# Node features projected by a matrix and summed over edges by destination

A Trainium2 kernel in Tile, and a series of changes to it. Each change is traced through the code, then its result is given.

The kernel counts edges per (source, destination) pair and multiplies those counts with the projected features `features @ w`. Vector and Scalar turn 514 edge columns, in six chunks, into packed fp8 one-hot words `so` and `do` in `mp_ring`, which has two slots per tag, and TensorE accumulates 257 DoubleRow matmuls into the PSUM tile `cpack_ps`. Meanwhile `transposes` and `project` fill `fw_sb` in fp16. The tail unpacks 3-bit counts into `ct_sb`, multiplies four quarters with `fw_sb`, stores them, and compares the sum of the counts with E; if they differ, `general_path` recomputes the result in fp32. The semaphore waits between engines are generated from the recorded reads and writes of each tile.

## The reference

~~~python
import numpy as np
def setup_inputs():
    N, E, D = 512, 65536, 1024
    return {
        "features": np.random.randn(N, D).astype(np.float32),
        "src": np.random.randint(0, N, size=(E,)).astype(np.int64),
        "dst": np.random.randint(0, N, size=(E,)).astype(np.int64),
        "w": np.random.randn(D, D).astype(np.float32),
    }
def reference(features, src, dst, w):
    N, D = features.shape
    src_feat = features[src]
    msg = src_feat @ w
    out = np.zeros((N, D), dtype=np.float32)
    np.add.at(out, dst, msg)
    return out.astype(np.float32)
import numpy as _np_drawn
_drawn = setup_inputs
def setup_inputs():
    _np_drawn.random.seed(125018694)
    return _drawn()
~~~

## The kernel

This version passes the check below.

~~~python
from contextlib import ExitStack
import concourse.bass as bass
import concourse.tile as tile
from concourse import bass_utils, mybir
from concourse._compat import with_exitstack
FP = mybir.dt.float32
FPH = mybir.dt.float16
BF = mybir.dt.bfloat16
I32 = mybir.dt.int32
U32 = mybir.dt.uint32
I16 = mybir.dt.int16
U8 = mybir.dt.uint8
F8 = mybir.dt.float8e5
ALU = mybir.AluOpType
ACTF = mybir.ActivationFunctionType
P = 128
N_NODES = 512
D = 1024
E = 65536
NCOLS = E // P
XCOLS = NCOLS + 2
CHUNKS = [64, 64, 112, 112, 104, 58]
FIRST = 2
CMAX = max(CHUNKS)
LANES = 8
WORD_BITS = (0x1F3 << 9) | 0x1DF
@with_exitstack
def kernel_body(
    ctx: ExitStack,
    tc: tile.TileContext,
    features: bass.AP,
    src: bass.AP,
    dst: bass.AP,
    w: bass.AP,
    out: bass.AP,
):
    nc = tc.nc
    N, Dm = features.shape
    E_ = src.shape[0]
    assert (N, Dm, E_) == (N_NODES, D, E), (N, Dm, E_)
    NS = N // P
    ND = Dm // P
    assert sum(CHUNKS) == XCOLS
    sb = ctx.enter_context(tc.tile_pool(name="mp_sb", bufs=1))
    psum = ctx.enter_context(tc.tile_pool(name="mp_psum", bufs=7, space=bass.MemoryType.PSUM))
    psum1 = ctx.enter_context(tc.tile_pool(name="mp_psum1", bufs=1, space=bass.MemoryType.PSUM))
    ring_ctx = tc.tile_pool(name="mp_ring", bufs=2)
    ring = ring_ctx.__enter__()
    ctx.enter_context(tc.manual_schedule())
    vec, act, pe, pool = nc.vector, nc.scalar, nc.tensor, nc.gpsimd
    src_raw = sb.tile([P, XCOLS, 2], I32, name="src_raw")
    dst_raw = sb.tile([P, XCOLS, 2], I32, name="dst_raw")
    src_v = src.rearrange("(p j) -> p j", p=P).bitcast(I32).rearrange("p (j t) -> p j t", t=2)
    dst_v = dst.rearrange("(p j) -> p j", p=P).bitcast(I32).rearrange("p (j t) -> p j t", t=2)
    starts = [sum(CHUNKS[:t]) for t in range(len(CHUNKS))]
    ca = starts[FIRST]
    nc.sync.dma_start(src_raw[:, 0:ca, :], src_v[:, 0:ca, :])
    nc.sync.dma_start(dst_raw[:, 0:ca, :], dst_v[:, 0:ca, :])
    ident = sb.tile([P, P], FPH, name="ident")
    pool.memset(ident[:], 1.0)
    pool.affine_select(ident[:], ident[:], pattern=[[-1, P]], compare_op=ALU.is_equal,
                       fill=0.0, base=0, channel_multiplier=1)
    f_sb = sb.tile([P, NS, D], FPH, name="f_sb")
    f_v = features.rearrange("(a i j) d -> i a j d", a=32, i=NS, j=4)
    for i in range(NS):
        pool.dma_start(f_sb[:, i, :], f_v[i])
    w_sb = sb.tile([P, ND, D], FPH, name="w_sb")
    w_v = w.rearrange("(m p) d -> p m d", p=P)
    pool.dma_start(w_sb[:, 0:4, 0:512], w_v[:, 0:4, 0:512])
    pool.dma_start(src_raw[:, ca:NCOLS, :], src_v[:, ca:, :])
    pool.dma_start(dst_raw[:, ca:NCOLS, :], dst_v[:, ca:, :])
    pool.dma_start(w_sb[:, 4:8, 0:512], w_v[:, 4:8, 0:512])
    pool.dma_start(w_sb[:, :, 512:D], w_v[:, :, 512:D])
    ones = sb.tile([P, ca], I32, name="ones")
    vec.memset(ones[:], 1)
    vec.memset(src_raw[:, NCOLS:XCOLS, :], -1)
    vec.memset(dst_raw[:, NCOLS:XCOLS, :], 0)
    u_t = sb.tile([P, XCOLS], I32, name="u_t")
    sh_t = sb.tile([P, XCOLS], I32, name="sh_t")
    e_t = sb.tile([P, XCOLS], I32, name="e_t")
    v_t = sb.tile([P, XCOLS], I32, name="v_t")
    vs_t = sb.tile([P, XCOLS], I32, name="vs_t")
    vd_t = sb.tile([P, ca], I32, name="vd_t")
    wi_t = sb.tile([P, XCOLS], I32, name="wi_t")
    dl_t = sb.tile([P, ca], I32, name="dl_t")
    kx_t = sb.tile([P, XCOLS, 4], I32, name="kx_t")
    lx_t = sb.tile([P, ca, 4], I32, name="lx_t")
    dk_t = sb.tile([P, XCOLS], I32, name="dk_t")
    z_t = sb.tile([P, CMAX, 4], I32, name="z_t")
    far_t = sb.tile([P, CMAX, LANES], FP, name="far_t")
    top = sb.tile([P, 1], FP, name="top")
    vec.memset(top[:], 158.0 * 8388608.0)
    bits_t = sb.tile([P, CMAX, LANES], I32, name="bits_t")
    pack_t = sb.tile([P, NCOLS], I32, name="pack_t")
    pair_t = sb.tile([P, NCOLS // 2], I32, name="pair_t")
    m_t = sb.tile([P, NCOLS // 2], I32, name="m_t")
    def codes(a, b):
        s, d = src_raw[:, a:b, 0], dst_raw[:, a:b, 0]
        vec.tensor_scalar(u_t[:, a:b], d, 1, 16, op0=ALU.logical_shift_right, op1=ALU.bitwise_and)
        vec.scalar_tensor_tensor(u_t[:, a:b], s, 12, u_t[:, a:b],
                                 op0=ALU.bitwise_and, op1=ALU.bitwise_or)
        act.activation(v_t[:, a:b], u_t[:, a:b], ACTF.Copy, bias=36.0, scale=3.0)
        vec.tensor_scalar(sh_t[:, a:b], s, 3, 3, op0=ALU.bitwise_and, op1=ALU.logical_shift_left)
        vec.tensor_scalar(e_t[:, a:b], d, 31 if b <= ca else 0x1DF, None, op0=ALU.bitwise_and)
    def values(a, b):
        if b <= ca:
            vec.tensor_tensor(vd_t[:, a:b], ones[:, a:b], e_t[:, a:b],
                              op=ALU.logical_shift_left)
        vec.tensor_tensor(vs_t[:, a:b], v_t[:, a:b], sh_t[:, a:b], op=ALU.logical_shift_left)
    def find_pairs(a, b):
        vec.scalar_tensor_tensor(pack_t[:, a:b], src_raw[:, a:b, 0], 9, dst_raw[:, a:b, 0],
                                 op0=ALU.logical_shift_left, op1=ALU.bitwise_or)
        act.activation(m_t[:, a // 2:b // 2], pack_t[:, a + 1:b:2], ACTF.Copy, bias=262144.0)
        pr = pair_t[:, a // 2:b // 2]
        vec.tensor_tensor(pr, pack_t[:, a:b:2], pack_t[:, a + 1:b:2], op=ALU.bitwise_xor)
        vec.tensor_scalar(pr, pr, WORD_BITS, None, op0=ALU.bitwise_and)
    def part_pairs(a, b):
        odd = vs_t[:, a + 1:b:2]
        vec.scalar_tensor_tensor(odd, pair_t[:, a // 2:b // 2], 0, odd,
                                 op0=ALU.not_equal, op1=ALU.mult)
    def take_out():
        mf = sb.tile([P, 1], FP, name="mf")
        mi = sb.tile([P, 1], I32, name="mi")
        vec.scalar_tensor_tensor(m_t[:], pair_t[:], 0, m_t[:], op0=ALU.is_equal, op1=ALU.mult,
                                 accum_out=mf[:])
        vec.tensor_copy(mi[:], mf[:])
        vec.tensor_scalar(src_raw[:, NCOLS:NCOLS + 1, 0], mi[:], 9, 512,
                          op0=ALU.logical_shift_right, op1=ALU.bitwise_xor)
        vec.tensor_scalar(dst_raw[:, NCOLS:NCOLS + 1, 0], mi[:], 511, None,
                          op0=ALU.bitwise_and)
    def lanes(to, key, x, k):
        act.activation(key, x, ACTF.Copy, bias=-(0.5 - 0.5 ** (k + 1)), scale=0.5 ** k)
        for l in range(0, LANES, 2):
            act.activation(to[:, :, l // 2], key, ACTF.Copy,
                           bias=-float(l + 65536 * (l + 1)), scale=65537.0)
    def s_lanes(a, b):
        lanes(kx_t[:, a:b], wi_t[:, a:b], src_raw[:, a:b, 0], 4)
    def d_lanes(a, b):
        lanes(lx_t[:, a:b], dl_t[:, a:b], dst_raw[:, a:b, 0], 6)
    def d_words(a, b):
        n = b - a
        act.activation(dk_t[:, a:b], e_t[:, a:b], ACTF.Copy, bias=-240.0)
        for l in range(0, LANES, 2):
            act.activation(z_t[:, :n, l // 2], dk_t[:, a:b], ACTF.Copy, scale=-65537.0,
                           bias=(64.0 * l + 31 - 240) * 65537 + 65536 * 65)
        act.activation(far_t[:, :n], z_t[:, :n].bitcast(I16), ACTF.Abs)
        act.activation(bits_t[:, :n], far_t[:, :n], ACTF.Relu, scale=-8388608.0, bias=top[:])
        xo = ring.tile([P, CMAX, LANES], I32, name="xo", tag="xo")
        act.activation(xo[:, :n].bitcast(U32), bits_t[:, :n].bitcast(FP), ACTF.Copy)
        return xo
    cpack_ps = psum1.tile([P, 256], FP, name="cpack_ps", padded_shape=[P, 512])
    def onehots(a, n, xo=None):
        b = a + n
        so = ring.tile([P, CMAX, 32], I32, name="so", tag="so")
        do = ring.tile([P, CMAX, 64], I32, name="do", tag="do")
        if xo is None:
            xo = ring.tile([P, CMAX, LANES], I32, name="xo", tag="xo")
            vec.scalar_tensor_tensor(
                xo[:, :n, :], lx_t[:, a:b].bitcast(I16), 0,
                vd_t[:, a:b].unsqueeze(2).broadcast_to([P, n, LANES]),
                op0=ALU.is_equal, op1=ALU.mult)
        kx = kx_t[:, a:b].bitcast(I16)
        vsb = vs_t[:, a:b].unsqueeze(2).broadcast_to([P, n, LANES])
        for p in range(32 // LANES):
            vec.scalar_tensor_tensor(
                so[:, :n, p * LANES:(p + 1) * LANES], kx, p * LANES, vsb,
                op0=ALU.is_equal, op1=ALU.mult)
        for k in range(8):
            o = do[:, :n, k * LANES:(k + 1) * LANES]
            if k <= 6:
                vec.tensor_scalar(o, xo[:, :n, :], 6 - k, 0x40404040,
                                  op0=ALU.logical_shift_left, op1=ALU.bitwise_and)
            else:
                vec.tensor_scalar(o, xo[:, :n, :], 1, 0x40404040,
                                  op0=ALU.logical_shift_right, op1=ALU.bitwise_and)
        return so, do
    def count(a, n, so, do):
        for c in range(0, n, 2):
            pe.matmul(
                cpack_ps[:],
                so[:, c:c + 2, :].bitcast(F8),
                do[:, c:c + 2, :].bitcast(F8),
                start=(a + c == 0),
                stop=(a + c == XCOLS - 2),
                perf_mode=mybir.MatmulPerfMode.DoubleRow,
                skip_group_check=True,
            )
    def idle(n):
        idle_ps = psum.tile([P, P], FP, name="idle_ps", tag="ps", padded_shape=[P, 512])
        for _ in range(n):
            pe.matmul(idle_ps[:], ident[:], ident[:], start=True, stop=True)
    ft_sb = sb.tile([P, ND, NS, P], FPH, name="ft_sb")
    fw_sb = sb.tile([P, NS, D], FPH, name="fw_sb")
    def transposes():
        for m2 in range(0, ND, 2):
            t_ps = psum.tile([P, 2, NS, P], FPH, name="t_ps", tag="ps")
            for m in range(2):
                for i in range(NS):
                    pe.transpose(t_ps[:, m, i, :], f_sb[:, i, (m2 + m) * P:(m2 + m + 1) * P],
                                 ident[:])
            act.copy(ft_sb[:, m2:m2 + 2], t_ps[:])
    def project(h, groups):
        ps = [psum.tile([P, 512], FP, name="p_ps", tag="ps") for _ in groups]
        for m in range(ND):
            for i, p_ps in zip(groups, ps):
                pe.matmul(p_ps[:], ft_sb[:, m, i, :], w_sb[:, m, h * 512:(h + 1) * 512],
                          start=(m == 0), stop=(m == ND - 1))
        for i, p_ps in zip(groups, ps):
            act.copy(fw_sb[:, i, h * 512:(h + 1) * 512], p_ps[:])
    c0 = CHUNKS[0]
    idle(72)
    codes(0, ca)
    s_lanes(0, c0)
    d_lanes(0, c0)
    find_pairs(0, ca)
    values(0, ca)
    part_pairs(0, ca)
    s_lanes(c0, ca)
    d_lanes(c0, ca)
    transposes()
    so, do = onehots(0, c0)
    count(0, c0, so, do)
    so, do = onehots(c0, ca - c0)
    spans = [(a, a + n) for a, n in zip(starts, CHUNKS)]
    s_lanes(*spans[2])
    find_pairs(ca, NCOLS)
    take_out()
    codes(ca, XCOLS)
    xos = {2: d_words(*spans[2])}
    s_lanes(*spans[3])
    values(ca, XCOLS)
    part_pairs(ca, NCOLS)
    project(0, range(NS))
    xos[3] = d_words(*spans[3])
    count(c0, ca - c0, so, do)
    for i in range(NS):
        if i == 2:
            s_lanes(*spans[4])
        project(1, [i])
    s_lanes(*spans[5])
    for t in range(FIRST, len(CHUNKS)):
        so, do = onehots(starts[t], CHUNKS[t], xos[t])
        if t + 2 < len(CHUNKS):
            xos[t + 2] = d_words(*spans[t + 2])
        count(starts[t], CHUNKS[t], so, do)
    idle(32)
    ring_ctx.__exit__(None, None, None)
    late = ctx.enter_context(tc.tile_pool(name="mp_late", bufs=1))
    cp_i = late.tile([P, 2, P], I32, name="cp_i")
    fld = late.tile([P, 4, NS, P], I32, name="fld")
    ct_sb = late.tile([P, 4, NS, P], FPH, name="ct_sb")
    accs = late.tile([P, 8], FP, name="accs")
    cp_v = cpack_ps.rearrange("p (b h lj) -> p h b lj", b=8, h=2)
    quarters = [(0, 0), (1, 0), (0, 1), (1, 1)]
    for q, (jd, lh) in enumerate(quarters):
        if jd == 0:
            vec.tensor_scalar(cp_i[:, lh].rearrange("p (b lj) -> p b lj", b=8), cp_v[:, lh],
                              32.0, None, op0=ALU.mult)
        for i in range(NS):
            vec.tensor_scalar(fld[:, q, i, :].rearrange("p (lj b) -> p lj b", b=8),
                              cp_i[:, lh].rearrange("p (b lj) -> p lj b", b=8),
                              3 * (i + 4 * jd), 7,
                              op0=ALU.logical_shift_right, op1=ALU.bitwise_and)
        act.activation(ct_sb[:, q], fld[:, q], ACTF.Copy, accum_out=accs[:, q:q + 1])
    mx_i = late.tile([P, 1], I32, name="mx_i")
    s1 = late.tile([P, 1], FP, name="s1")
    one_f = late.tile([P, 1], FP, name="one_f")
    lost = late.tile([1, 1], I32, name="lost")
    vec.memset(one_f[:], 1.0)
    vec.tensor_reduce(mx_i[:], cp_i[:], axis=mybir.AxisListType.XY, op=ALU.max)
    vec.tensor_scalar(accs[:, 4:5], mx_i[:], float(1 << 24), -4194304.0,
                      op0=ALU.is_ge, op1=ALU.mult)
    out_v = out.rearrange("(h l j r) d -> h j l r d", h=2, l=4, j=2)
    for q, (jd, lh) in enumerate(quarters):
        out_sb = late.tile([P, D], FP, name=f"out_sb{q}")
        for h in range(2):
            o_ps = psum.tile([P, 512], FP, name="o_ps", tag="ps")
            for i in range(NS):
                pe.matmul(o_ps[:], ct_sb[:, q, i, :], fw_sb[:, i, h * 512:(h + 1) * 512],
                          start=(i == 0), stop=(i == NS - 1))
            o = out_sb[:, h * 512:(h + 1) * 512]
            if h == 0:
                act.copy(o, o_ps[:])
            else:
                vec.tensor_copy(o, o_ps[:])
            nc.sync.dma_start(out_v[lh, jd][:, :, h * 512:(h + 1) * 512], o)
        if q == 0:
            vec.tensor_reduce(s1[:], accs[:, 0:5], axis=mybir.AxisListType.X, op=ALU.add)
        if q == 1:
            sum_ps = psum.tile([1, 1], FP, name="sum_ps", tag="ps", padded_shape=[P, 512])
            pe.matmul(sum_ps[:], s1[:], one_f[:], start=True, stop=True)
            vec.tensor_scalar(lost[:], sum_ps[:], float(E), None, op0=ALU.not_equal)
    flag = nc.values_load(lost[0:1, 0:1], min_val=0, max_val=1)
    with tc.If(flag > 0):
        general_path(tc, psum, features, w, out, src_raw, dst_raw)
def general_path(tc, psum, features, w, out, src_raw, dst_raw):
    nc = tc.nc
    vec, pe = nc.vector, nc.tensor
    NS, ND = N_NODES // P, D // P
    with tc.tile_pool(name="gp_sb", bufs=1) as gp:
        f32 = gp.tile([P, NS, D], FP, name="gp_f")
        nc.gpsimd.dma_start(f32[:], features.rearrange("(i p) d -> p i d", p=P))
        w32 = gp.tile([P, ND, D], FP, name="gp_w")
        nc.gpsimd.dma_start(w32[:], w.rearrange("(m p) d -> p m d", p=P))
        iota = gp.tile([P, N_NODES], FP, name="gp_iota")
        row = gp.tile([P, 1], FP, name="gp_row")
        vec.memset(iota[:], 1.0)
        vec.memset(row[:], -1.0)
        vec.tensor_tensor_scan(iota[:], iota[:], iota[:], row[:], op0=ALU.mult, op1=ALU.add)
        ks = gp.tile([P, NCOLS], FP, name="gp_ks")
        kd = gp.tile([P, NCOLS], FP, name="gp_kd")
        vec.tensor_copy(ks[:], src_raw[:, 0:NCOLS, 0])
        vec.tensor_copy(kd[:], dst_raw[:, 0:NCOLS, 0])
        zero = gp.tile([P, N_NODES], BF, name="gp_zero")
        vec.memset(zero[:], 0.0)
        c_ps = [psum.tile([P, N_NODES], FP, name=f"gp_c{i}", tag="ps") for i in range(NS)]
        for i in range(NS):
            pe.matmul(c_ps[i][:], zero[:, 0:P], zero[:], start=True, stop=False,
                      skip_group_check=True)
        so = gp.tile([P, N_NODES], BF, name="gp_so")
        do = gp.tile([P, N_NODES], BF, name="gp_do")
        with tc.For_i(0, NCOLS, 1) as c:
            vec.tensor_scalar(so[:], iota[:], ks[:, bass.ds(c, 1)], None, op0=ALU.is_equal)
            vec.tensor_scalar(do[:], iota[:], kd[:, bass.ds(c, 1)], None, op0=ALU.is_equal)
            for i in range(NS):
                pe.matmul(c_ps[i][:], so[:, i * P:(i + 1) * P], do[:], start=False, stop=False,
                          skip_group_check=True)
        for i in range(NS):
            pe.matmul(c_ps[i][:], zero[:, 0:P], zero[:], start=False, stop=True,
                      skip_group_check=True)
        c32 = gp.tile([P, NS, N_NODES], FP, name="gp_c32")
        for i in range(NS):
            vec.tensor_copy(c32[:, i, :], c_ps[i][:])
        at32 = gp.tile([P, ND, N_NODES], FP, name="gp_at")
        for m in range(ND):
            a_ps = psum.tile([P, N_NODES], FP, name="gp_aps", tag="ps")
            for i in range(NS):
                pe.matmul(a_ps[:], f32[:, i, m * P:(m + 1) * P], c32[:, i, :],
                          start=(i == 0), stop=(i == NS - 1))
            vec.tensor_copy(at32[:, m, :], a_ps[:])
        for q in range(NS):
            for h in range(2):
                o_ps = psum.tile([P, 512], FP, name="gp_ops", tag="ps")
                for m in range(ND):
                    pe.matmul(o_ps[:], at32[:, m, q * P:(q + 1) * P],
                              w32[:, m, h * 512:(h + 1) * 512],
                              start=(m == 0), stop=(m == ND - 1))
                o_sb = gp.tile([P, 512], FP, name="gp_o", bufs=2)
                vec.tensor_copy(o_sb[:], o_ps[:])
                nc.gpsimd.dma_start(out[q * P:(q + 1) * P, h * 512:(h + 1) * 512], o_sb[:])
_INS = ['features', 'src', 'dst', 'w']
_OUTS = [((512, 1024), 'float32')]
def kernel(**inputs):
    import numpy as _np
    import concourse.bacc as _bacc
    import concourse.tile as _tile
    from concourse import mybir as _mybir
    from concourse.bass_utils import run_bass_kernel_spmd as _run
    nc = _bacc.Bacc("TRN2", target_bir_lowering=False, num_devices=1)
    arrays, args = {}, []
    for name in _INS:
        a = _np.ascontiguousarray(inputs[name])
        if a.dtype.kind in "iu":
            a = a.astype(_np.int64)
        arrays[f"in_{name}_dram"] = a
        args.append(nc.dram_tensor(f"in_{name}_dram", a.shape, _mybir.dt.from_np(a.dtype), kind="ExternalInput").ap())
    for i, (shape, dtype) in enumerate(_OUTS):
        dt = _mybir.dt.from_np(_np.dtype(dtype))
        args.append(nc.dram_tensor(f"out_{i}_dram", shape, dt, kind="ExternalOutput").ap())
    with _tile.TileContext(nc) as tc:
        kernel_body(tc, *args)
    r = _run(nc, [arrays], core_ids=[0])
    got = tuple(r.results[0][f"out_{i}_dram"] for i in range(len(_OUTS)))
    return got[0]
~~~

## The check

Each version is built for the chip and then run in the instruction-level simulator with its race detector on. The run must end, and the outputs must be finite and agree with the reference within bounds. A version can fail by a data race (a PSUM bank conflict among them), a semaphore race, a deadlock, NaN or inf, wrong values, a read of memory that it has not written, or a refusal by the build. The simulator fills memory that was never written with NaN and refuses most reads of bytes that still belong to an earlier tile. Tile gives a tile its slot at its first write; tiles of one tag take their slots in the order in which the code first writes them, while other ready work may be reordered; a deadlock over slots is found when the kernel is built.

## Change 1, to the kernel above

~~~diff
--- before.py
+++ after.py
@@ -243,7 +243,7 @@
         if t + 2 < len(CHUNKS):
             xos[t + 2] = d_words(*spans[t + 2])
         count(starts[t], CHUNKS[t], so, do)
-    idle(32)
+    idle(5)
     ring_ctx.__exit__(None, None, None)
     late = ctx.enter_context(tc.tile_pool(name="mp_late", bufs=1))
     cp_i = late.tile([P, 2, P], I32, name="cp_i")
~~~

The change shortens the final run of filler matmuls, issued by `idle` after the last `count`, from 32 to 5, just before the `mp_ring` pool is closed and `mp_late` opened. Two things are to be checked: whether tiles of `mp_late` are written only after the last readers of `so`, `do` and `xo` are done, and whether every read of `cpack_ps` follows the last matmul of `count`.

In the last pass, t = 5, eight `vec.tensor_scalar` instructions read `xo`, and `count` issues 29 matmuls over 58 columns that read `so` and `do`. Each matmul of `idle` reads `ident`, a tile of `mp_sb`, and writes `idle_ps`, so it touches no tile of `mp_ring`. A ring tile's release depends on all its accessors, and a tile of `mp_late` on those bytes is first written after that release. This set of accessors is the same for 5 fillers as for 32.

`count` writes `cpack_ps` 257 times, the last with `a + c` = 512 and `stop=True`. The first reader is the `vec.tensor_scalar` that takes `cp_v[:, lh]`, and its recorded dependency waits for that matmul. The Trainium skill's PSUM page states that matmuls complete in program order, so the other 256 are done too.

`cpack_ps` is padded to a full 2 KiB bank beside the seven of `mp_psum`, so the `start=True` in `idle` clears bits in another bank. Both places hold.

Verdict: it passes the check.

Result: the version passed the check.

## Change 2, to the kernel above

~~~diff
--- before.py
+++ after.py
@@ -60,6 +60,8 @@
     pool.memset(ident[:], 1.0)
     pool.affine_select(ident[:], ident[:], pattern=[[-1, P]], compare_op=ALU.is_equal,
                        fill=0.0, base=0, channel_multiplier=1)
+    gate = sb.tile([P, 1], I32, name="gate")
+    pool.tensor_copy(gate[:], dst_raw[:, 0:1, 0])
     f_sb = sb.tile([P, NS, D], FPH, name="f_sb")
     f_v = features.rearrange("(a i j) d -> i a j d", a=32, i=NS, j=4)
     for i in range(NS):
@@ -137,15 +139,15 @@
         lanes(kx_t[:, a:b], wi_t[:, a:b], src_raw[:, a:b, 0], 4)
     def d_lanes(a, b):
         lanes(lx_t[:, a:b], dl_t[:, a:b], dst_raw[:, a:b, 0], 6)
-    def d_words(a, b):
-        n = b - a
+    def d_far(a, b):
         act.activation(dk_t[:, a:b], e_t[:, a:b], ACTF.Copy, bias=-240.0)
         for l in range(0, LANES, 2):
-            act.activation(z_t[:, :n, l // 2], dk_t[:, a:b], ACTF.Copy, scale=-65537.0,
+            act.activation(z_t[:, 0:b - a, l // 2], dk_t[:, a:b], ACTF.Copy, scale=-65537.0,
                            bias=(64.0 * l + 31 - 240) * 65537 + 65536 * 65)
-        act.activation(far_t[:, :n], z_t[:, :n].bitcast(I16), ACTF.Abs)
+        act.activation(far_t[:, 0:b - a], z_t[:, 0:b - a].bitcast(I16), ACTF.Abs)
+    def d_words(n):
+        xo = ring.tile([P, CMAX, LANES], I32, name="xo", tag="xo")
         act.activation(bits_t[:, :n], far_t[:, :n], ACTF.Relu, scale=-8388608.0, bias=top[:])
-        xo = ring.tile([P, CMAX, LANES], I32, name="xo", tag="xo")
         act.activation(xo[:, :n].bitcast(U32), bits_t[:, :n].bitcast(FP), ACTF.Copy)
         return xo
     cpack_ps = psum1.tile([P, 256], FP, name="cpack_ps", padded_shape=[P, 512])
@@ -221,28 +223,27 @@
     so, do = onehots(0, c0)
     count(0, c0, so, do)
     so, do = onehots(c0, ca - c0)
-    spans = [(a, a + n) for a, n in zip(starts, CHUNKS)]
-    s_lanes(*spans[2])
+    b = ca + CHUNKS[2]
+    s_lanes(ca, b)
     find_pairs(ca, NCOLS)
     take_out()
     codes(ca, XCOLS)
-    xos = {2: d_words(*spans[2])}
-    s_lanes(*spans[3])
+    d_far(ca, b)
+    xo = d_words(b - ca)
     values(ca, XCOLS)
     part_pairs(ca, NCOLS)
     project(0, range(NS))
-    xos[3] = d_words(*spans[3])
     count(c0, ca - c0, so, do)
     for i in range(NS):
-        if i == 2:
-            s_lanes(*spans[4])
         project(1, [i])
-    s_lanes(*spans[5])
     for t in range(FIRST, len(CHUNKS)):
-        so, do = onehots(starts[t], CHUNKS[t], xos[t])
-        if t + 2 < len(CHUNKS):
-            xos[t + 2] = d_words(*spans[t + 2])
-        count(starts[t], CHUNKS[t], so, do)
+        a, n = starts[t], CHUNKS[t]
+        so, do = onehots(a, n, xo)
+        if t + 1 < len(CHUNKS):
+            s_lanes(a + n, a + n + CHUNKS[t + 1])
+            d_far(a + n, a + n + CHUNKS[t + 1])
+            xo = d_words(CHUNKS[t + 1])
+        count(a, n, so, do)
     idle(32)
     ring_ctx.__exit__(None, None, None)
     late = ctx.enter_context(tc.tile_pool(name="mp_late", bufs=1))
~~~

The change adds a `gate` copy on the Pool engine, splits `d_words` into `d_far` and `d_words`, and prepares each later chunk's lanes and words one chunk ahead inside the loop. Two things are to be checked: whether each `xo` takes its slot only after that slot's earlier tile has been read, and whether `kx_t` and `far_t` hold the right chunk when `onehots` and `d_words` read them.

Tag `xo` has two slots and six tiles: one from each of the two early `onehots` calls, one from `xo = d_words(b - ca)`, three from the loop. A tile's readers are the eight `vec.tensor_scalar` instructions of its own `onehots`. The third tile reuses the slot read in `onehots(0, c0)`. At t = 2, 3 and 4, `d_words(CHUNKS[t + 1])` reuses the slot of chunk t - 1, whose `onehots` stands earlier in the code. Every release therefore comes from earlier instructions, and no wait runs forward.

`s_lanes` fills `kx_t` for columns 128 to 240 before the loop, then 240 to 352, 352 to 456 and 456 to 514, each one pass before the `onehots` that reads them. `codes(ca, XCOLS)` writes `e_t` before the first `d_far`. Each `d_far` is followed directly by its own `d_words` with the same width, and the next `ACTF.Abs` that rewrites `far_t` depends on the preceding `ACTF.Relu` read. `gate` reads column 0 of `dst_raw` after its load. Both places hold.

Verdict: it passes the check.

Result: the version passed the check.

## Change 3, to the kernel above

~~~diff
--- before.py
+++ after.py
@@ -251,22 +251,59 @@
     ct_sb = late.tile([P, 4, NS, P], FPH, name="ct_sb")
     accs = late.tile([P, 8], FP, name="accs")
     cp_v = cpack_ps.rearrange("p (b h lj) -> p h b lj", b=8, h=2)
+    out_v = out.rearrange("(h l c r) d -> h c r l d", h=2, l=4, c=2)
     quarters = [(0, 0), (1, 0), (0, 1), (1, 1)]
-    for q, (jd, lh) in enumerate(quarters):
-        if jd == 0:
-            vec.tensor_scalar(cp_i[:, lh].rearrange("p (b lj) -> p b lj", b=8), cp_v[:, lh],
-                              32.0, None, op0=ALU.mult)
-        for i in range(NS):
-            vec.tensor_scalar(fld[:, q, i, :].rearrange("p (lj b) -> p lj b", b=8),
-                              cp_i[:, lh].rearrange("p (b lj) -> p lj b", b=8),
-                              3 * (i + 4 * jd), 7,
-                              op0=ALU.logical_shift_right, op1=ALU.bitwise_and)
-        act.activation(ct_sb[:, q], fld[:, q], ACTF.Copy, accum_out=accs[:, q:q + 1])
     mx_i = late.tile([P, 1], I32, name="mx_i")
     s1 = late.tile([P, 1], FP, name="s1")
     one_f = late.tile([P, 1], FP, name="one_f")
     lost = late.tile([1, 1], I32, name="lost")
+    junk = late.tile([P, NS * P], FPH, name="junk")
+    o_ps = {}
+    def convert(lh):
+        vec.tensor_scalar(cp_i[:, lh].rearrange("p (b lj) -> p b lj", b=8), cp_v[:, lh],
+                          32.0, None, op0=ALU.mult)
+    def fields(q):
+        jd, lh = quarters[q]
+        for i in range(NS):
+            vec.tensor_scalar(fld[:, q, i, :].rearrange("p (j b l) -> p j b l", j=4, b=8),
+                              cp_i[:, lh].rearrange("p (b l j) -> p j b l", b=8, l=4),
+                              3 * (i + 4 * jd), 7,
+                              op0=ALU.logical_shift_right, op1=ALU.bitwise_and)
+    def cast(q):
+        act.activation(ct_sb[:, q], fld[:, q], ACTF.Copy, accum_out=accs[:, q:q + 1])
+    def product(q, a, b):
+        o_ps[q, a] = psum.tile([P, b - a], FP, name="o_ps", tag="ps", padded_shape=[P, 512])
+        for i in range(NS):
+            pe.matmul(o_ps[q, a][:], ct_sb[:, q, i, :], fw_sb[:, i, a:b],
+                      start=(i == 0), stop=(i == NS - 1))
+    def deliver(eng, q, a, b, queue=nc.sync):
+        jd, lh = quarters[q]
+        o = late.tile([P, b - a], FP, name=f"o{q}_{a}")
+        (act.copy if eng is act else vec.tensor_copy)(o[:], o_ps[q, a][:])
+        queue.dma_start(out_v[lh, jd][:, :, a:b], o[:])
     vec.memset(one_f[:], 1.0)
+    convert(0)
+    fields(0)
+    for i in range(NS):
+        act.copy(ct_sb[:, 0, i, :], fld[:, 0, i, :])
+    product(0, 0, 512)
+    product(0, 512, D)
+    fields(1)
+    cast(1)
+    act.activation(junk[:], ct_sb[:, 0], ACTF.Copy, accum_out=accs[:, 0:1])
+    product(1, 0, 512)
+    product(1, 512, D)
+    deliver(vec, 0, 0, 512)
+    deliver(act, 0, 512, D)
+    convert(1)
+    fields(2)
+    cast(2)
+    product(2, 0, 512)
+    product(2, 512, D)
+    deliver(vec, 1, 0, 512)
+    deliver(act, 1, 512, D)
+    fields(3)
+    cast(3)
     vec.tensor_reduce(mx_i[:], cp_i[:], axis=mybir.AxisListType.XY, op=ALU.max)
     vec.tensor_scalar(accs[:, 4:5], mx_i[:], float(1 << 24), -4194304.0,
                       op0=ALU.is_ge, op1=ALU.mult)
~~~

The change rebuilds the tail from helper functions, reorders the columns that `fields` produces, and adds `deliver` calls for two quarters ahead of the existing output loop. Two things are to be checked: whether the column order in `ct_sb` matches the row order of every `out_v` through which `out` is written, and whether `accs[:, 0:5]` is complete and correct when `s1` is reduced.

`fields` orders the columns of `ct_sb` as 32j + 4b + l, and the first `out_v`, `"(h l c r) d -> h c r l d"`, takes partition 4r + l with r = 8j + b, so the four `deliver` calls match. Before the kept loop, `out_v` is bound again to `"(h l j r) d -> h j l r d"`, which takes partition 32l + r, so the loop stores to wrong rows. That fault shows only in a run. `accs` gets columns 0 to 3 from the `junk` activation and three `cast` calls, and column 4 from `ALU.is_ge`, all before `s1` is reduced.

The build decides first. In 32-byte units per partition, `mp_sb` holds 88,992 bytes. `mp_late` holds 39,072: 16,384 in `out_sb`, 8,192 in four `o{q}_{a}` tiles, 1,024 in `junk`, 13,472 in the rest. The Trainium skill's SBUF page gives about 208 KiB usable, 212,992 bytes, which leaves about 84,928. `general_path` opens `gp_sb` while both pools stay open, and its tiles need 87,072. The pool does not fit.

Verdict: the build refuses it.

Result: the version was refused by the build.

~~~text
ValueError: Not enough space for pool "gp_sb" with 85.03125 kb per partition, max_allocated=0 in MemoryType.SB. There was 82.78125 kb per partition left
  Pool allocated at kernel.py:337
  line 408, in kernel: kernel_body(tc, *args)
~~~

## Change 4, to the kernel above

~~~diff
--- before.py
+++ after.py
@@ -66,12 +66,9 @@
         pool.dma_start(f_sb[:, i, :], f_v[i])
     w_sb = sb.tile([P, ND, D], FPH, name="w_sb")
     w_v = w.rearrange("(m p) d -> p m d", p=P)
-    pool.dma_start(w_sb[:, 0:4, 0:512], w_v[:, 0:4, 0:512])
-    pool.dma_start(src_raw[:, ca:NCOLS, :], src_v[:, ca:, :])
-    pool.dma_start(dst_raw[:, ca:NCOLS, :], dst_v[:, ca:, :])
-    pool.dma_start(w_sb[:, 4:8, 0:512], w_v[:, 4:8, 0:512])
-    pool.dma_start(w_sb[:, :, 512:D], w_v[:, :, 512:D])
-    ones = sb.tile([P, ca], I32, name="ones")
+    for h in range(2):
+        pool.dma_start(w_sb[:, :, h * 512:(h + 1) * 512], w_v[:, :, h * 512:(h + 1) * 512])
+    ones = sb.tile([P, XCOLS], I32, name="ones")
     vec.memset(ones[:], 1)
     vec.memset(src_raw[:, NCOLS:XCOLS, :], -1)
     vec.memset(dst_raw[:, NCOLS:XCOLS, :], 0)
@@ -270,8 +267,8 @@
     vec.tensor_reduce(mx_i[:], cp_i[:], axis=mybir.AxisListType.XY, op=ALU.max)
     vec.tensor_scalar(accs[:, 4:5], mx_i[:], float(1 << 24), -4194304.0,
                       op0=ALU.is_ge, op1=ALU.mult)
-    out_v = out.rearrange("(h l j r) d -> h j l r d", h=2, l=4, j=2)
     for q, (jd, lh) in enumerate(quarters):
+        r = 256 * jd + P * lh
         out_sb = late.tile([P, D], FP, name=f"out_sb{q}")
         for h in range(2):
             o_ps = psum.tile([P, 512], FP, name="o_ps", tag="ps")
@@ -283,7 +280,7 @@
                 act.copy(o, o_ps[:])
             else:
                 vec.tensor_copy(o, o_ps[:])
-            nc.sync.dma_start(out_v[lh, jd][:, :, h * 512:(h + 1) * 512], o)
+            nc.sync.dma_start(out[r:r + P, h * 512:(h + 1) * 512], o)
         if q == 0:
             vec.tensor_reduce(s1[:], accs[:, 0:5], axis=mybir.AxisListType.X, op=ALU.add)
         if q == 1:
~~~

The change loads `w_sb` in two halves, drops the Pool-queue loads of `src_raw` and `dst_raw`, widens `ones`, and stores each quarter to 128 consecutive rows of `out`. Two things are to be checked: whether columns `ca` to `NCOLS` of `src_raw` and `dst_raw` are written before `find_pairs` reads them, and whether row `r` onward matches the nodes in that quarter's `ct_sb` columns.

`src_raw` has 514 columns and `ca` is 128. `nc.sync.dma_start` writes columns 0 to 128, the `vec.memset` writes 512 to 514, and `take_out` later rewrites column 512; `dst_raw` has the same writers. These ranges leave out columns 128 to 512. After the second `onehots`, `s_lanes(*spans[2])` opens with a Scalar activation on `src_raw[:, a:b, 0]` for columns 128 to 240, and `find_pairs(ca, NCOLS)` opens with a Vector instruction that takes `src_raw` columns 128 to 512 as its first input. Neither has a write to wait for, so both read bytes of `src_raw` that hold nothing.

The columns of `ct_sb` are ordered 32l + 8j + b for nodes 256·lh + 64l + 32·jd + 8j + b. Quarter 0 holds nodes 0 to 31, 64 to 95, 128 to 159 and 192 to 223, yet `out[r:r + P` stores it to rows 0 to 127. This second fault would give wrong values, but the stores stand in the tail, behind counts built from the unwritten columns, so the read is met first.

Verdict: it reads memory that it has not written, or goes out of bounds.

Result: the version read memory that it had not written, or went out of bounds.

~~~text
RuntimeError: Attempt to read data for sbuf tensor src_raw_69 (id: 6) accessed memory that's uninitialized
~~~

## Change 5, on top of change 1

~~~diff
--- before.py
+++ after.py
@@ -19,7 +19,7 @@
 E = 65536
 NCOLS = E // P
 XCOLS = NCOLS + 2
-CHUNKS = [64, 64, 112, 112, 104, 58]
+CHUNKS = [40, 64, 112, 104, 88, 66, 40]
 FIRST = 2
 CMAX = max(CHUNKS)
 LANES = 8
@@ -60,6 +60,14 @@
     pool.memset(ident[:], 1.0)
     pool.affine_select(ident[:], ident[:], pattern=[[-1, P]], compare_op=ALU.is_equal,
                        fill=0.0, base=0, channel_multiplier=1)
+    ones = sb.tile([P, ca], I32, name="ones")
+    top = sb.tile([P, 1], FP, name="top")
+    blank = sb.tile([P, 512], FPH, name="blank")
+    pool.memset(ones[:], 1)
+    pool.memset(top[:], 158.0 * 8388608.0)
+    pool.memset(src_raw[:, NCOLS:XCOLS, :], -1)
+    pool.memset(dst_raw[:, NCOLS:XCOLS, :], 0)
+    vec.memset(blank[:], 0.0)
     f_sb = sb.tile([P, NS, D], FPH, name="f_sb")
     f_v = features.rearrange("(a i j) d -> i a j d", a=32, i=NS, j=4)
     for i in range(NS):
@@ -71,10 +79,6 @@
     pool.dma_start(dst_raw[:, ca:NCOLS, :], dst_v[:, ca:, :])
     pool.dma_start(w_sb[:, 4:8, 0:512], w_v[:, 4:8, 0:512])
     pool.dma_start(w_sb[:, :, 512:D], w_v[:, :, 512:D])
-    ones = sb.tile([P, ca], I32, name="ones")
-    vec.memset(ones[:], 1)
-    vec.memset(src_raw[:, NCOLS:XCOLS, :], -1)
-    vec.memset(dst_raw[:, NCOLS:XCOLS, :], 0)
     u_t = sb.tile([P, XCOLS], I32, name="u_t")
     sh_t = sb.tile([P, XCOLS], I32, name="sh_t")
     e_t = sb.tile([P, XCOLS], I32, name="e_t")
@@ -88,8 +92,6 @@
     dk_t = sb.tile([P, XCOLS], I32, name="dk_t")
     z_t = sb.tile([P, CMAX, 4], I32, name="z_t")
     far_t = sb.tile([P, CMAX, LANES], FP, name="far_t")
-    top = sb.tile([P, 1], FP, name="top")
-    vec.memset(top[:], 158.0 * 8388608.0)
     bits_t = sb.tile([P, CMAX, LANES], I32, name="bits_t")
     pack_t = sb.tile([P, NCOLS], I32, name="pack_t")
     pair_t = sb.tile([P, NCOLS // 2], I32, name="pair_t")
@@ -186,9 +188,9 @@
                 skip_group_check=True,
             )
     def idle(n):
-        idle_ps = psum.tile([P, P], FP, name="idle_ps", tag="ps", padded_shape=[P, 512])
+        idle_ps = psum.tile([P, 512], FP, name="idle_ps", tag="ps")
         for _ in range(n):
-            pe.matmul(idle_ps[:], ident[:], ident[:], start=True, stop=True)
+            pe.matmul(idle_ps[:], blank[:, 0:P], blank[:], start=True, stop=True)
     ft_sb = sb.tile([P, ND, NS, P], FPH, name="ft_sb")
     fw_sb = sb.tile([P, NS, D], FPH, name="fw_sb")
     def transposes():
@@ -208,10 +210,10 @@
         for i, p_ps in zip(groups, ps):
             act.copy(fw_sb[:, i, h * 512:(h + 1) * 512], p_ps[:])
     c0 = CHUNKS[0]
-    idle(72)
-    codes(0, ca)
+    idle(14)
     s_lanes(0, c0)
     d_lanes(0, c0)
+    codes(0, ca)
     find_pairs(0, ca)
     values(0, ca)
     part_pairs(0, ca)
@@ -237,7 +239,7 @@
         if i == 2:
             s_lanes(*spans[4])
         project(1, [i])
-    s_lanes(*spans[5])
+    s_lanes(spans[5][0], XCOLS)
     for t in range(FIRST, len(CHUNKS)):
         so, do = onehots(starts[t], CHUNKS[t], xos[t])
         if t + 2 < len(CHUNKS):
@@ -251,22 +253,59 @@
     ct_sb = late.tile([P, 4, NS, P], FPH, name="ct_sb")
     accs = late.tile([P, 8], FP, name="accs")
     cp_v = cpack_ps.rearrange("p (b h lj) -> p h b lj", b=8, h=2)
+    out_v = out.rearrange("(h l c r) d -> h c r l d", h=2, l=4, c=2)
     quarters = [(0, 0), (1, 0), (0, 1), (1, 1)]
-    for q, (jd, lh) in enumerate(quarters):
-        if jd == 0:
-            vec.tensor_scalar(cp_i[:, lh].rearrange("p (b lj) -> p b lj", b=8), cp_v[:, lh],
-                              32.0, None, op0=ALU.mult)
-        for i in range(NS):
-            vec.tensor_scalar(fld[:, q, i, :].rearrange("p (lj b) -> p lj b", b=8),
-                              cp_i[:, lh].rearrange("p (b lj) -> p lj b", b=8),
-                              3 * (i + 4 * jd), 7,
-                              op0=ALU.logical_shift_right, op1=ALU.bitwise_and)
-        act.activation(ct_sb[:, q], fld[:, q], ACTF.Copy, accum_out=accs[:, q:q + 1])
     mx_i = late.tile([P, 1], I32, name="mx_i")
     s1 = late.tile([P, 1], FP, name="s1")
     one_f = late.tile([P, 1], FP, name="one_f")
     lost = late.tile([1, 1], I32, name="lost")
+    junk = late.tile([P, NS * P], FPH, name="junk")
+    o_ps = {}
+    def convert(lh):
+        vec.tensor_scalar(cp_i[:, lh].rearrange("p (b lj) -> p b lj", b=8), cp_v[:, lh],
+                          32.0, None, op0=ALU.mult)
+    def fields(q):
+        jd, lh = quarters[q]
+        for i in range(NS):
+            vec.tensor_scalar(fld[:, q, i, :].rearrange("p (j b l) -> p j b l", j=4, b=8),
+                              cp_i[:, lh].rearrange("p (b l j) -> p j b l", b=8, l=4),
+                              3 * (i + 4 * jd), 7,
+                              op0=ALU.logical_shift_right, op1=ALU.bitwise_and)
+    def cast(q):
+        act.activation(ct_sb[:, q], fld[:, q], ACTF.Copy, accum_out=accs[:, q:q + 1])
+    def product(q, a, b):
+        o_ps[q, a] = psum.tile([P, b - a], FP, name="o_ps", tag="ps", padded_shape=[P, 512])
+        for i in range(NS):
+            pe.matmul(o_ps[q, a][:], ct_sb[:, q, i, :], fw_sb[:, i, a:b],
+                      start=(i == 0), stop=(i == NS - 1))
+    def deliver(eng, q, a, b, queue=nc.sync):
+        jd, lh = quarters[q]
+        o = late.tile([P, b - a], FP, name=f"o{q}_{a}")
+        (act.copy if eng is act else vec.tensor_copy)(o[:], o_ps[q, a][:])
+        queue.dma_start(out_v[lh, jd][:, :, a:b], o[:])
     vec.memset(one_f[:], 1.0)
+    convert(0)
+    fields(0)
+    for i in range(NS):
+        act.copy(ct_sb[:, 0, i, :], fld[:, 0, i, :])
+    product(0, 0, 512)
+    product(0, 512, D)
+    fields(1)
+    cast(1)
+    act.activation(junk[:], ct_sb[:, 0], ACTF.Copy, accum_out=accs[:, 0:1])
+    product(1, 0, 512)
+    product(1, 512, D)
+    deliver(vec, 0, 0, 512)
+    deliver(act, 0, 512, D)
+    convert(1)
+    fields(2)
+    cast(2)
+    product(2, 0, 512)
+    product(2, 512, D)
+    deliver(vec, 1, 0, 512)
+    deliver(act, 1, 512, D)
+    fields(3)
+    cast(3)
     vec.tensor_reduce(mx_i[:], cp_i[:], axis=mybir.AxisListType.XY, op=ALU.max)
     vec.tensor_scalar(accs[:, 4:5], mx_i[:], float(1 << 24), -4194304.0,
                       op0=ALU.is_ge, op1=ALU.mult)
~~~

The change uses seven chunks, moves several memsets, feeds `idle` from `blank`, and rebuilds the tail with helpers and a new `fields` order ahead of the existing output loop. Two things are to be checked: whether `kx_t` and `xos` cover every chunk up to `XCOLS` before `onehots` reads them, and whether the `ct_sb` column order matches every `out_v` used to write `out`.

The seven chunks sum to 514 and start at 0, 40, 104, 216, 320, 408 and 474. Five `s_lanes` calls cover `kx_t` up to 408, and `s_lanes(spans[5][0], XCOLS)` covers the rest. `xos[2]` and `xos[3]` precede the loop, and passes 2, 3 and 4 make entries 4, 5 and 6. That place holds.

`fields` orders `ct_sb` as 32j + 4b + l. The kept loop runs after `out_v` is bound again to `"(h l j r) d -> h j l r d"`, whose order is 32l + 8j + b, so its stores land on wrong rows. That fault needs a run.

The build comes before. In 32-byte units `mp_sb` takes 89,344 bytes per partition: `blank` adds 1,024, and `ca` = 104 saves 672. `mp_late` takes 39,072, since `junk` and four `o{q}_{a}` tiles stand beside four `out_sb` tiles of 4,096. Of the 208 KiB (212,992 bytes) that the Trainium skill's SBUF page counts as usable, about 84,576 remain. `gp_sb`, opened with both pools still held, needs 87,072 and is refused.

Verdict: the build refuses it.

Result: the version was refused by the build.

~~~text
ValueError: Not enough space for pool "gp_sb" with 85.03125 kb per partition, max_allocated=0 in MemoryType.SB. There was 82.4375 kb per partition left
  Pool allocated at kernel.py:339
  line 410, in kernel: kernel_body(tc, *args)
~~~
